# A change to a kernel

A Trainium2 kernel in Tile. Each change is traced through the code before it is run; then its result is given, and at the end why.

## The inputs

From the reference program:

~~~python
D_MODEL = 1024
BATCH = 1
SEQ = 1024
DEPTH = 1
MIX_WIDTH = D_MODEL
ATT_WIDTH = MIX_WIDTH // 2
GMLP_WIDTH = MIX_WIDTH - ATT_WIDTH
ATT_HEAD_DIM = 64
N_ATT_HEADS = ATT_WIDTH // ATT_HEAD_DIM
N_GMLP_GROUPS = 8
GMLP_GROUP_DIM = GMLP_WIDTH // N_GMLP_GROUPS
CHUNK = 128
Q_BLOCK = 128
D_FF = 2816
CONV_WIDTH = 3
EPS = 1e-6
Q_END = ATT_WIDTH
K_END = 2 * ATT_WIDTH
V_END = 3 * ATT_WIDTH
U_END = V_END + GMLP_WIDTH
G_END = U_END + GMLP_WIDTH
IN_COLS = G_END + N_ATT_HEADS
kernel_name = "fox_gmlp_convffn_hybrid"
_drawn_inputs = setup_inputs
def setup_inputs(seed: int = 0) -> dict:
    key = jax.random.key(seed)
    ks = jax.random.split(key, 16)
    f32 = jnp.float32
    x = jax.random.normal(ks[0], (BATCH, SEQ, D_MODEL), f32)
    norm_mix_g = 1.0 + 0.02 * jax.random.normal(ks[1], (DEPTH, D_MODEL), f32)
    w_in = jax.random.normal(ks[2], (DEPTH, D_MODEL, IN_COLS), f32) * D_MODEL ** -0.5
    b_forget = 2.0 + 0.5 * jax.random.normal(ks[3], (DEPTH, N_ATT_HEADS), f32)
    gmlp_norm_g = 1.0 + 0.02 * jax.random.normal(ks[4], (DEPTH, GMLP_WIDTH), f32)
    w_spatial = jax.random.normal(ks[5], (DEPTH, N_GMLP_GROUPS, CHUNK, CHUNK), f32) * CHUNK ** -0.5
    b_spatial = 1.0 + 0.1 * jax.random.normal(ks[6], (DEPTH, N_GMLP_GROUPS, CHUNK), f32)
    w_out = jax.random.normal(ks[7], (DEPTH, MIX_WIDTH, D_MODEL), f32) * MIX_WIDTH ** -0.5
    norm_ffn_g = 1.0 + 0.02 * jax.random.normal(ks[8], (DEPTH, D_MODEL), f32)
    w_up = jax.random.normal(ks[9], (DEPTH, D_MODEL, 2 * D_FF), f32) * D_MODEL ** -0.5
    conv_w = jax.random.normal(ks[10], (DEPTH, CONV_WIDTH, 2 * D_FF), f32) * CONV_WIDTH ** -0.5
    conv_b = 0.01 * jax.random.normal(ks[11], (DEPTH, 2 * D_FF), f32)
    w_down = jax.random.normal(ks[12], (DEPTH, D_FF, D_MODEL), f32) * D_FF ** -0.5
    norm_final_g = 1.0 + 0.02 * jax.random.normal(ks[13], (D_MODEL,), f32)
    return {"x": x, "norm_mix_g": norm_mix_g, "w_in": w_in, "b_forget": b_forget,
            "gmlp_norm_g": gmlp_norm_g, "w_spatial": w_spatial, "b_spatial": b_spatial,
            "w_out": w_out, "norm_ffn_g": norm_ffn_g, "w_up": w_up, "conv_w": conv_w,
            "conv_b": conv_b, "w_down": w_down, "norm_final_g": norm_final_g}
def setup_inputs(seed=0):
    import zlib
    import numpy as np
    out = dict(_drawn_inputs(seed))
    spreads = {}
    factors = {'norm_mix_g': 3.543,
     'gmlp_norm_g': 8.0,
     'norm_ffn_g': 4.552,
     'conv_b': 22.153,
     'norm_final_g': 7.537}
    for name, (base, spread) in spreads.items():
        noise = np.random.default_rng([zlib.crc32(name.encode()), seed]).standard_normal(out[name].shape)
        drawn = base * np.exp(spread * noise) if base else spread * noise
        out[name] = __import__('jax').numpy.asarray(drawn.astype(out[name].dtype))
    for name, factor in factors.items():
        out[name] = (out[name] * factor).astype(out[name].dtype)
    return out
~~~

## The kernel

This version passes the check below. Parts that the changes do not touch are left out, as marked.

~~~python
from contextlib import ExitStack
import concourse.bass as bass
import concourse.tile as tile
from concourse import mybir
from concourse.masks import make_identity
from concourse._compat import with_exitstack
F32 = mybir.dt.float32
F32R = mybir.dt.float32r
BF16 = mybir.dt.bfloat16
AF = mybir.ActivationFunctionType
ALU = mybir.AluOpType
AX = mybir.AxisListType
P = 128
EPS = 1e-6
BIG = 3.0e38
NFF = 22
WARM = 11
FILLS = {(-1, j): 1 for j in (5, 3, 2)} | {(h, s): 1 for h in range(6) for s in ((0, 2, 4) if h == 0 else (1, 4))}
FCFG = ("b", 4, 4)
C_G1, C_BS, C_CW = 0, 8, 16
C_CB = C_CW + 44 * 3
C_N = C_CB + 44
class Line:
    def __init__(self, eng, tc):
        self.eng, self.tc, self.on, self.last = eng, tc, False, None
# ... lines 26 to 31 left out
            def behind(*args, **kw):
                r = f(*args, **kw)
                after(self.tc, r, floor)
                return r
            return behind
        def call(*args, **kw):
            r = f(*args, **kw)
            if self.last is not None:
                after(self.tc, r, self.last)
            self.last = r
            return r
        return call
def after(tc, later, earlier):
    tc.add_manual_dep(later.ins, earlier.ins.name, mybir.DependencyInfo(
        mybir.DependencyClass.NoSync, mybir.DependencyReason.DATA), reason="order")
@with_exitstack
def block_kernel(ctx: ExitStack, tc: tile.TileContext, xT, xtok, wuv, wv0, wv1, wqk, cpk, bfv,
# ... lines 49 to 51 left out
    cst = ctx.enter_context(tc.tile_pool(name="cst", bufs=1))
    sml = ctx.enter_context(tc.tile_pool(name="sml", bufs=4))
    early = tc.alloc_tile_pool(name="early", bufs=1)
    raws = tc.alloc_tile_pool(name="raws", bufs=1, side="right")
    late = tc.alloc_tile_pool(name="late", bufs=1, side="right")
    drm = ctx.enter_context(tc.tile_pool(name="drm", bufs=1, space=bass.MemoryType.DRAM))
    FILL = FILLS
    FTAG, FB, BB = FCFG
    psa = tc.alloc_tile_pool(name="psa", bufs=4, space=bass.MemoryType.PSUM)
    uid = [0]
    def nm(s):
        uid[0] += 1
        return f"{s}_{uid[0]}"
    BUFS = {"x1": 2, "x2": 2, "t3": 1, "t2": 1, "t01": 1, "V": 4, "H": 4, "wy": 2, "gg": 2,
            "pt": 3, "G": 4, "A": 2, "whl": 4, "raw": 4}
    LATE = ("A", "G", "whl", "pt")
    def sb(tag, shape, dt=F32):
        return (raws if tag == "raw" else late if tag in LATE else early).tile(shape, dt, tag=tag, bufs=BUFS[tag], name=nm(tag))
    def bank():
        return psa.tile([P, 512], F32, tag="b", bufs=BB, name=nm("pb"))
    def fbank():
        return psa.tile([P, 512], F32, tag=FTAG, bufs=FB, name=nm("pf"))
    def sbank():
        return psa.tile([P, 512], F32, tag="s", name=nm("ps"))
    def f32(ap):
        return ap.bitcast(F32)
    cp = cst.tile([P, C_N], F32, name="cp")
    g1 = cst.tile([P, 8], F32, name="g1")
    act.dma_start(out=g1, in_=cpk[:, C_G1:C_G1 + 8])
    bs = cp[:, C_BS:C_BS + 8]
    eps = cst.tile([P, 1], F32, name="eps")
    one = cst.tile([P, 1], F32, name="one")
    lim = cst.tile([P, 1], F32, name="lim")
# ... lines 85 to 89 left out
    for _ in range(WARM):
# ... lines 91 to 93 left out
    ident = cst.tile([P, P], F32, name="ident")
    make_identity(nc, ident)
    maskb = cst.tile([P, P], BF16, name="maskb")
# ... lines 97 to 99 left out
    pad = cst.tile([P, 17], F32, name="pad")
    dve.memset(pad, 0.0)
    zf = cst.tile([P, 8, 17], F32, name="zf")
    rstd1 = cst.tile([P, 8], F32, name="rstd1")
    ss1 = cst.tile([P, 8], F32, name="ss1")
    qd = drm.tile([8, 2, 64, 1024], F32, name="qd")
    kd = drm.tile([8, 2, 64, 1024], F32, name="kd")
    rbd = drm.tile([8, P], F32, name="rbd")
    ncr = drm.tile([8, 1024], F32, name="ncr")
    ncd = drm.tile([2, 8, 1024], F32, name="ncd")
    oned = drm.tile([2, 1024], F32, name="oned")
    vd = drm.tile([2, P, 4, 256], F32, name="vd")
    hpd = drm.tile([8, P, 1024], F32, name="hpd")
    h2d = drm.tile([8, P, 1024], F32, name="h2d")
    hx = drm.tile([NFF // 2, 8, P, 512], F32, name="hx")
    rsd = drm.tile([8, 8, P], F32, name="rsd")
    def split_w(src, hl, hi_eng="act", lo_eng="dve"):
        h, l = hl
        if hi_eng == "act":
            act.copy(h, src)
        elif hi_eng == "pool":
            pool.tensor_copy(h, src)
        else:
            dve.tensor_copy(h, src)
        eng = dve if lo_eng == "dve" else pool
        return eng.tensor_tensor(out=l, in0=src, in1=f32(h), op=ALU.subtract)
    gates = {}
    def behind(inst, key):
        if key in gates:
            after(tc, inst, gates[key])
    def xset(tags):
        return [sb(t, [P, 2, 2, 512], F32R) for t in tags]
    RAW = {n: [sb(t, [P, 2, 512]) for t in tags] for n, tags in (
        ("x21", ("V", "V")), ("x11", ("H", "H")), ("x22", ("x1", "x2")), ("x12", ("t3", "t2")))}
    XS = {n: xset(tags) for n, tags in (("B11", ("V", "V")), ("T2", ("H", "H")), ("B21", ("x1", "x2")))}
    def xs(n, hl, k):
        return XS[n][k // 2][:, hl, k % 2, :]
    def x2(n, hl, j):
        return XS[n][j][:, hl, :, :]
    def gk(k):
        return g1[:, k:k + 1]
    def xr(n, k):
        return RAW[n][k // 2][:, k % 2, :]
    def load_x(n, k, row, hf):
        sp.dma_start(out=xr(n, k), in_=xT[row * P:(row + 1) * P, hf * 512:hf * 512 + 512])
    lo, hi = slice(0, 512), slice(512, 1024)
    RTAG = ("wy", "wy", "whl", "whl", "whl", "whl")
    rn = [0]
    def ring(dt=F32R, n=512):
        rn[0] += 1
        return sb(RTAG[(rn[0] - 1) % 6], [P, 2, n], dt)
    def psq(tag):
        return psa.tile([P, 512], F32, tag="b" if tag in "ab" else "s", bufs=4, name=nm("q" + tag))
    def own(n, src, k, row):
        act.activation(xs(n, 0, k), src, AF.Copy, scale=gk(row))
        dve.scalar_tensor_tensor(out=xs(n, 1, k), in0=src, scalar=gk(row), in1=f32(xs(n, 0, k)),
                                 op0=ALU.mult, op1=ALU.subtract)
    def hl_of(n, j, src):
        act.copy(x2(n, 0, j), src)
        dve.tensor_tensor(out=x2(n, 1, j), in0=src, in1=f32(x2(n, 0, j)), op=ALU.subtract)
    tj = sb("G", [P, 2, 2, 512])
    tmp = [[sb("pt", [P, 2, 512]) for _ in range(3)], [sb("t01", [P, 2, 512]), tj[:, 0], tj[:, 1]]]
    ua = [sb("raw", [P, 2, 512]) for _ in range(4)]
    gb = []
    for k in range(4):
        load_x("x11", k, k, 0)
        sp.dma_start(out=ua[k][:, 0, :], in_=wuv[k, :, 0, :])
    sp.dma_start(out=cp, in_=cpk)
    for k in range(4):
        load_x("x21", k, 4 + k, 0)
        sp.dma_start(out=ua[k][:, 1, :], in_=wuv[k, :, 1, :])
    for k in range(4):
        load_x("x12", k, k, 1)
    for k in range(4):
        load_x("x22", k, 4 + k, 1)
    wl = sb("A", [P, 3, 2, 264])
    for k in range(3):
# ... lines 177 to 180 left out
    for p_ in range(2):
        t = sb("G", [P, 2, 2, 512])
        for j in range(2):
            sp.dma_start(out=t[:, j], in_=wuv[2 * p_ + j, :, 2:4, :])
            gb.append(t[:, j])
    vgt = [sb("G", [P, 4, 512]) for _ in range(2)]
    ut = [sb("A", [P, 4, 512]) for _ in range(2)]
    def tsplit(src, gate=None, n=512):
        w = ring(n=n)
        d = split_w(src, (w[:, 0], w[:, 1]))
        if gate:
            behind(d, gate)
        return w
    def tmul(banks, w, n, k, first, apart=False, ms_=range(4), own=True):
        ops = [(m, c) for m in ms_ for c in range(3)]
        for m, c in sorted(ops, key=lambda o: (o[1] > 0, o)) if apart else ops:
            ms = slice(m * P, (m + 1) * P)
            xi, wi = ((0, 0), (0, 1), (1, 0))[c]
            pe.matmul(banks[m], xs(n, xi, k)[:, ms], w[:, wi, :], start=(first and k == 0 and c == 0 and (own or m % 2 == 0)),
                      stop=(k == 3 and c == 2), skip_group_check=True)
    def tprod(banks, src, n, first):
        for k in range(4):
            tmul(banks, tsplit(src(k)), n, k, first)
    def gelu(t, tt):
        act.activation(t, t, AF.Gelu_apprx_tanh, scale=rstd1[:, tt:tt + 1])
    B = [bank() for _ in range(4)]
    S = [sbank() for _ in range(4)]
    act.on = dve.on = True
    for k in range(4):
        own("B11", xr("x11", k), k, k)
        tmul(B, tsplit(ua[k][:, 0, :]), "B11", k, True, apart=(k == 0))
    for k in range(4):
        own("B21", xr("x21", k), k, 4 + k)
        tmul(S, tsplit(ua[k][:, 1, :]), "B21", k, True)
    for m in range(4):
        act.copy(vgt[0][:, m, :], B[m])
    for j in range(2):
        dve.tensor_tensor(out=tmp[j][0], in0=RAW["x11"][j], in1=RAW["x12"][j], op=ALU.subtract)
    def half(banks):
        return [b[:, 0:264] for b in banks]
    def values_low(k):
        for i, n in ((0, "B11"), (1, "B21")):
            tmul(half(B), tsplit(wl[:, k, i, :] if k < 3 else wl3[i], n=264), n, k, i == 0)
    def keep(banks, hf):
        t = ring(F32).rearrange("p a (b c) -> p (a b) c", c=256)
        for m in range(4):
            act.copy(t[:, m, :], banks[m][:, 0:256])
            act.copy(zf[:, 4 * hf + m, 0:8], banks[m][:, 256:264])
        sp.dma_start(out=vd[hf], in_=t)
    def t2_of(j):
        t1, t2, t3 = tmp[j]
        for c in range(2):
            k = 2 * j + c
            act.activation(t3[:, c], xr("x22", k), AF.Copy, scale=gk(4 + k))
            dve.scalar_tensor_tensor(out=t2[:, c], in0=t1[:, c], scalar=gk(k), in1=t3[:, c],
                                     op0=ALU.mult, op1=ALU.add)
    values_low(0)
    t2_of(0)
    values_low(1)
    t2_of(1)
    hl_of("T2", 0, tmp[0][1])
    hl_of("T2", 1, tmp[1][1])
    values_low(2)
    for m in range(4):
        dve.tensor_tensor(out=ut[0][:, m, :], in0=S[m], in1=vgt[0][:, m, :], op=ALU.add)
    values_low(3)
    act.on = dve.on = False
    s2 = []
    def sum23(k):
        a11, a21, a22 = ua[k][:, 0, :], gb[k][:, 0, :], gb[k][:, 1, :]
        s2.append(sb("gg", [P, 512]))
        dve.tensor_tensor(out=a11, in0=a21, in1=a11, op=ALU.add)
        dve.tensor_tensor(out=s2[k], in0=a11, in1=a22, op=ALU.add)
    def sum4(k):
        a12 = ua[k][:, 1, :]
        return pool.tensor_tensor(out=a12, in0=s2[k], in1=a12, op=ALU.add)
    sum23(0)
    sum23(1)
    for k in range(4):
        tmul(S, tsplit(s2[k]), "T2", k, True)
        s4 = sum4(k)
        if k < 2:
            sum23(k + 2)
    keep(B, 0)
    B, S = S, B
    for j in range(2):
        t1, t2, t3 = tmp[j]
        for c in range(2):
            k = 2 * j + c
            dve.scalar_tensor_tensor(out=t3[:, c], in0=xr("x12", k), scalar=gk(k), in1=t3[:, c],
                                     op0=ALU.mult, op1=ALU.subtract)
    XS["B22"] = xset(("t3", "t2"))
    for k in range(4):
        own("B22", xr("x22", k), k, 4 + k)
    XS["T3"] = xset(("x1", "x2"))
    for j in range(2):
        hl_of("T3", j, tmp[j][2])
    for w in gb:
        after(tc, pool.tensor_tensor(out=w[:, 0, :], in0=w[:, 0, :], in1=w[:, 1, :], op=ALU.add), s4)
    tprod(S, lambda k: ua[k][:, 0, :], "T3", True)
    for m in range(4):
        dve.tensor_tensor(out=ut[1][:, m, :], in0=B[m], in1=vgt[0][:, m, :], op=ALU.subtract)
    XS["T1"] = xset(("H", "H"))
    for j in range(2):
        for c in range(2):
            own("T1", tmp[j][0][:, c], 2 * j + c, 2 * j + c)
    xa = [sb("t01", [P, 1024]), sb("pt", [P, 1024])]
    for tt in range(8):
        sp.dma_start(out=xa[tt % 2], in_=xtok[tt * P:(tt + 1) * P, :])
        act.activation(xa[tt % 2], xa[tt % 2], AF.Square, accum_out=ss1[:, tt:tt + 1])
    act.activation(rstd1, ss1, AF.Sqrt, bias=eps[:, 0:1], scale=1.0 / 1024)
    dve.reciprocal(rstd1, rstd1)
    rb = sb("t01", [P, 1024])
    act.dma_start(out=rbd.rearrange("a p -> p a"), in_=rstd1)
    sp.dma_start(out=rb, in_=rbd.rearrange("a b -> (a b)").unsqueeze(0).to_broadcast((P, 1024)))
    tprod(B, lambda k: gb[k][:, 0, :], "T1", True)
    for m in range(4):
        dve.tensor_tensor(out=vgt[1][:, m, :], in0=ut[1][:, m, :], in1=S[m], op=ALU.add)
    for j in range(2):
        t2 = tmp[j][1]
        for c in range(2):
            k = 2 * j + c
            dve.scalar_tensor_tensor(out=t2[:, c], in0=xr("x21", k), scalar=gk(4 + k), in1=t2[:, c],
                                     op0=ALU.mult, op1=ALU.subtract)
    XS["T4"] = xset(("V", "V"))
    for j in range(2):
        hl_of("T4", j, tmp[j][1])
    tprod(S, lambda k: gb[k][:, 1, :], "T4", False)
    wh = []
    for ks in (range(3), (3,)):
        t = sb("G", [P, len(ks), 2, 264])
# ... lines 312 to 314 left out
    for m in range(4):
        dve.tensor_tensor(out=vgt[1][:, m, :], in0=vgt[1][:, m, :], in1=B[m], op=ALU.subtract)
        gelu(ut[0][:, m, :], m)
    tprod(B, lambda k: ua[k][:, 1, :], "B22", False)
    for m in range(4):
        gelu(vgt[1][:, m, :], 4 + m)
        dve.tensor_tensor(out=vgt[0][:, m, :], in0=ut[1][:, m, :], in1=S[m], op=ALU.add)
        gelu(vgt[0][:, m, :], m)
    def product(ps, w, n, first):
        c = 0
        for k in range(4):
            ks = slice(k * P, (k + 1) * P)
            for wi, xi in ((0, 0), (0, 1), (1, 0)):
                pe.matmul(ps, w[:, wi, ks], xs(n, xi, k), start=(first and c == 0), stop=(c == 11),
                          skip_group_check=True)
                c += 1
    class Weights:
        def __init__(self, i):
            self.a, self.b = sb("raw", [P, 2, 512]), sb("raw", [P, 2, 512])
            sp.dma_start(out=self.a, in_=wqk[i, :, 2:4, :])
            sp.dma_start(out=self.b, in_=wqk[i, :, 0:2, :])
            self.w = {}
            self.src = {"A11": self.a[:, 0, :], "A12": self.a[:, 1, :], "A22": self.b[:, 1, :]}
        def split(self, *names):
            for n in names:
                self.w[n] = tsplit(self.src[n])
        def sums(self):
            a11, a21, a22 = self.a[:, 0, :], self.b[:, 0, :], self.b[:, 1, :]
            s2_ = sb("gg", [P, 512])
            pool.tensor_tensor(out=a11, in0=a21, in1=a11, op=ALU.add)
            pool.tensor_tensor(out=s2_, in0=a11, in1=a22, op=ALU.add)
            pool.tensor_tensor(out=a21, in0=a21, in1=a22, op=ALU.add)
            self.src.update({"S3": a11, "S2": s2_, "S1": a21})
        def last_sum(self):
            a12 = self.a[:, 1, :]
            pool.tensor_tensor(out=a12, in0=self.src["S2"], in1=a12, op=ALU.add)
            self.src["S4"] = a12
    gms = cst.tile([P, 64], F32, name="gms")
    def gate_part(hf, t):
        sq = sb("pt", [P, 2, 512])
        act.activation(sq, vgt[hf][:, t:t + 2, :], AF.Square)
        r = gms[:, hf * 32 + t * 8:hf * 32 + t * 8 + 16]
        dve.tensor_reduce(out=r, in_=sq.rearrange("p t (g d) -> p (t g) d", d=64), axis=AX.X, op=ALU.add)
    def gate_norm():
        act.activation(gms, gms, AF.Sqrt, bias=eps[:, 0:1], scale=1.0 / 64)
        dve.reciprocal(gms, gms)
        for hf in (1, 0):
            for t in (0, 2):
                v3 = vgt[hf][:, t:t + 2, :].rearrange("p t (g d) -> p (t g) d", d=64)
                r = gms[:, hf * 32 + t * 8:hf * 32 + t * 8 + 16]
                dve.tensor_tensor(out=v3, in0=v3, in1=r.unsqueeze(2).to_broadcast((P, 16, 64)), op=ALU.mult)
    gate_part(1, 0)
    gate_part(1, 2)
    S = [sbank() for _ in range(4)]
    def values_high(k):
        t = wh[k]
        pool.tensor_tensor(out=t[:, 1, :], in0=t[:, 0, :], in1=t[:, 1, :], op=ALU.add)
        tmul(half(S), tsplit(t[:, 0, :], n=264), "T3", k, True)
        tmul(half(S), tsplit(t[:, 1, :], n=264), "B22", k, False)
    values_high(0)
    values_high(1)
    W = [Weights(0)]
# ... lines 377 to 381 left out
    values_high(3)
    keep(S, 1)
    for m in range(4):
        dve.tensor_tensor(out=ut[1][:, m, :], in0=B[m], in1=ut[1][:, m, :], op=ALU.subtract)
# ... lines 386 to 390 left out
    def q1(i, tag):
        qa = psq(tag)
        xu[i] = sb("pt", [P, 2, 512])
        product(qa, W[i].w["A11"], "B11", True)
        act.copy(xu[i][:, 0, :], qa)
        return qa
    qa = q1(0, "a")
    q2 = psq("a")
    product(q2, W[0].w["A12"], "B21", True)
    def forget():
        c = sb("gg", [P, 512])
        r = sb("gg", [P, 512], F32R)
        bfb = c[:, 136:144]
        tri, ones = r[:, 0:P], r[:, P:2 * P]
        sp.dma_start(out=bfb, in_=bfv.to_broadcast((P, 8)))
        one128 = one[:, 0:1].to_broadcast((P, P))
        act.copy(ones, one128)
        sp.dma_start(out=oned.rearrange("s (t p) -> (s t) p", p=P), in_=f32(ones[0:16, :]))
        dve.scalar_tensor_tensor(out=tri, in0=maskb, scalar=0.0, in1=ident, op0=ALU.is_gt, op1=ALU.add)
        return c, r
    def forget_sums(c, r):
        bfb, z, e = c[:, 136:144], c[:, 144:208], c[:, 208:272]
        tri, ones, lh, ll = r[:, 0:P], r[:, P:2 * P], r[:, 256:320], r[:, 320:384]
        v3 = lambda t: t.rearrange("p (h t) -> p h t", h=8)
        dve.tensor_tensor(out=v3(z), in0=zf[:, :, 0:8].rearrange("p t h -> p h t"),
                          in1=rstd1.unsqueeze(1).to_broadcast((P, 8, 8)), op=ALU.mult)
# ... lines 417 to 419 left out
        act.activation(e, e, AF.Ln, bias=one[:, 0:1])
        dve.tensor_scalar(out=z, in0=z, scalar1=-1.0, scalar2=0.0, op0=ALU.mult, op1=ALU.max)
        dve.tensor_tensor(out=z, in0=z, in1=e, op=ALU.add)
        dve.tensor_copy(lh, z)
        dve.tensor_tensor(out=ll, in0=z, in1=f32(lh), op=ALU.subtract)
        yield
        ps = sbank()
        for o, m in ((64, tri), (128, ones)):
            pe.matmul(ps[:, o:o + 64], m, lh, start=True, stop=False)
            pe.matmul(ps[:, o:o + 64], m, ll, start=False, stop=True)
        whole, run = v3(ps[:, 128:192]), v3(e)
        dve.memset(run[:, :, 0:1], 0.0)
        for tt in range(1, 8):
# ... lines 433 to 441 left out
    tq, tk = sb("G", [P, 2, 1024]), sb("G", [P, 2, 1024])
    def emit(t, dst, i, scale, parts):
        for o in parts:
            dve.scalar_tensor_tensor(out=t[:, 1, o], in0=t[:, 1, o], scalar=scale, in1=rb[:, o],
                                     op0=ALU.mult, op1=ALU.mult)
            act.copy(t[:, 0, o].bitcast(F32R), t[:, 1, o])
            dve.tensor_tensor(out=t[:, 1, o], in0=t[:, 1, o], in1=t[:, 0, o], op=ALU.subtract)
            for j in range(2):
                sp.dma_start(out=dst[2 * i + j].rearrange("s d t -> d s t")[:, :, o], in_=t[j * 64:(j + 1) * 64, :, o])
# ... lines 451 to 464 left out
    def qk_step(i, qa, nxt):
        w, t = W[i], xu[i]
        x1, u2 = t[:, 0, :], t[:, 1, :]
# ... lines 468 to 502 left out
        if i == 3:
            gates["queries"] = d
            emit(tk, kd, i, 1.0, (lo, hi))
        emit(tq, qd, i, -0.125, (hi,))
        return qa
    gg = []
    def gate_gain(hf):
        if not gg:
            gg.append(sb("gg", [P, 512]))
            sp.dma_start(out=gg[0], in_=ggain.to_broadcast((P, 512)))
        for t in (0, 2):
            v = vgt[hf][:, t:t + 2, :]
            behind(dve.tensor_tensor(out=v, in0=v, in1=gg[0].unsqueeze(1).to_broadcast((P, 2, 512)), op=ALU.mult), "queries")
    W[0].split("S2", "S3")
    fsum = forget_sums(*fg)
    next(fsum)
    for i in range(4):
        qa = qk_step(i, qa, nxt_of(i))
    wvr = []
    for k in range(4):
        t = sb("raw", [P, 2, 256])
        sp.dma_start(out=t, in_=wv1[k])
        wvr.append(t)
    w0 = [tsplit(wvr[k].rearrange("p a b -> p (a b)"), "keys" if k < 2 else "queries") for k in range(4)]
    gate_gain(0)
    vgs = [sb("H", [P, 2, 2, 8, 64], F32R) for _ in range(4)]
    def gate_split(hf):
        for c in range(4):
            src = vgt[hf][:, :, c * P:(c + 1) * P].rearrange("p t (g d) -> p g t d", g=2)
            h = vgs[c][:, 0, :, hf * 4:hf * 4 + 4, :]
            l = vgs[c][:, 1, :, hf * 4:hf * 4 + 4, :]
            act.copy(h, src)
            x = dve.tensor_tensor(out=l, in0=src, in1=f32(h), op=ALU.subtract)
            if hf and c > 1:
                behind(x, "keys")
    gate_split(1)
    gate_split(0)
    gates.clear()
    V = []
    def evac_v(tt, hf, ps):
        v = V[tt // 2][:, tt % 2, 4 * hf:4 * hf + 4]
        p3 = ps.rearrange("p (h d) -> p h d", h=4)
        act.activation(v[:, :, 0, :], p3, AF.Copy, scale=rstd1[:, tt:tt + 1])
        dve.scalar_tensor_tensor(out=v[:, :, 1, :], in0=p3, scalar=rstd1[:, tt:tt + 1],
                                 in1=f32(v[:, :, 0, :]), op0=ALU.mult, op1=ALU.subtract)
    def kept(hf):
        t = ring(F32).rearrange("p a (b c) -> p (a b) c", c=256)
        sp.dma_start(out=t, in_=vd[hf])
        for j in range(4):
            if j % 2 == 0:
                V.append(sb("V", [P, 2, 8, 2, 64], F32R))
            evac_v(4 * hf + j, 0, t[:, j, :])
    kept(0)
    sgT = [None] * 4
    order = []
    def seq(m):
        if order:
            after(tc, m, order[0])
        order[:] = [m]
    queued = []
    def sg_load(hf):
        wrs = []
        for kp in range(2):
            wr = sb("raw", [P, 2, 512])
            queued[:] = [sp.dma_start(out=wr, in_=wos[hf, kp])]
            after(tc, queued[0], loads[0])
            wrs += [wr[:, 0, :], wr[:, 1, :]]
        return wrs
    splits = []
    def sg_split(wr, hi="act"):
        w = sb("whl", [P, 2, 512], F32R)
        splits[:] = [split_w(wr, (w[:, 0], w[:, 1]), hi, "pool")]
        return w
    def spatial():
        wr = sb("pt", [P, 8, P])
        sp.dma_start(out=wr, in_=wsp)
        pool.affine_select(out=wr, in_=wr, pattern=[[0, 8], [1, P]], compare_op=ALU.is_ge,
                           fill=0.0, base=0, channel_multiplier=-1)
        ws = [sb("wy", [P, 8, P], F32R) for _ in range(2)]
        act.on = dve.on = True
        split_w(wr, ws)
        act.activation(pad[:, 0:1], eps, AF.Exp)
        for m in range(4):
            evac_v(4 + m, 1, VH[m])
        tmp = [sb("pt", [P, 4, 256]) for _ in range(2)]
        for g in range(8):
            c, j = g // 2, g % 2
            ps = bank()
            pe.matmul(ps, ws[0][:, g, :], vgs[c][:, 0, j], start=True, stop=False)
            pe.matmul(ps, ws[0][:, g, :], vgs[c][:, 1, j], start=False, stop=False)
            m = pe.matmul(ps, ws[1][:, g, :], vgs[c][:, 0, j], start=False, stop=True)
            v3 = lambda t: t.rearrange("p (t d) -> p t d", d=64)
            u = [ut[hf][:, :, g * 64:(g + 1) * 64] for hf in range(2)]
            dve.scalar_tensor_tensor(out=u[0], in0=v3(ps[:, 0:256]), scalar=bs[:, g:g + 1], in1=u[0],
                                     op0=ALU.add, op1=ALU.mult)
            t = tmp[g // 4][:, g % 4, :]
            def second():
                act.activation(t, ps[:, 256:512], AF.Identity, bias=bs[:, g:g + 1])
                x = pool.tensor_tensor(out=u[1], in0=v3(t), in1=u[1], op=ALU.mult)
                after(tc, x, splits[0])
            if g < 7:
                second()
        seq(m)
        return second
    def turn_sg(hf, c, ps):
        if hf == 0:
            sgT[c] = sb("G", [P, 2, 1024], F32R)
        for t in range(4):
            seq(pe.transpose(ps[:, t * P:(t + 1) * P], ut[hf][:, t, c * P:(c + 1) * P], ident))
        return ps
    def sg_o(hf):
        return slice(hf * 512, hf * 512 + 512)
    def sg_hi(hf, c, ps):
        act.copy(sgT[c][:, 0, sg_o(hf)], ps)
    def sg_lo(hf, c, ps):
        dve.tensor_tensor(out=sgT[c][:, 1, sg_o(hf)], in0=ps, in1=f32(sgT[c][:, 0, sg_o(hf)]), op=ALU.subtract)
# ... lines 619 to 626 left out
    S = [sbank() for _ in range(4)]
    def vbank(tt):
        return S[(2, 3, 0, 1)[tt // 2]][:, tt % 2 * 256:tt % 2 * 256 + 256]
    VH, VL = [vbank(4 + m) for m in range(4)], [vbank(m) for m in range(4)]
    a1 = [w0[k][:, :, 0:256] for k in range(4)]
    for k in range(4):
        tmul(VH, a1[k], "T3", k, True, own=False)
    for k in range(4):
        tmul(VL, w0[k][:, :, 256:512], "B21", k, True, own=False)
    for k in range(4):
        pool.tensor_tensor(out=wvr[k][:, 1, :], in0=wvr[k][:, 0, :], in1=wvr[k][:, 1, :], op=ALU.add)
    loads, rows = [None] * 8, [None] * 8
    a2s, b2s = sb("x2", [P, 2, 1024], F32R), sb("x2", [P, 2, 1024], F32R)
    abs_, places = [None] * 8, {}
    def head_loads(h):
        ab = sb("x1", [P, 2, 1024], F32R)
        abs_[h] = ab
        hh = h % 2
        sp.dma_start(out=f32(ab[:, 0, :]), in_=qd[h].rearrange("s d t -> (s d) t"))
        for s in range(2):
            sp.dma_start(out=f32(ab[s * 64:s * 64 + 64, 1, :]), in_=kd[h, 0])
        sp.dma_start(out=f32(a2s[0:64, hh, :]), in_=qd[h, 0])
        if h < 2:
            sp.dma_start(out=f32(a2s[64:66, hh, :]), in_=oned)
        loads[h] = sp.dma_start(out=f32(b2s[0:64, hh, :]), in_=kd[h, 1])
        if h:
            loads[h] = sp.dma_start(out=f32(b2s[64:66, hh, :]), in_=ncd[:, h, :])
        rows[h] = sml.tile([P, 8], F32, tag="rs", name=nm("rs"))
    head_loads(0)
    for k in range(4):
        tmul(VL, a1[k], "B11", k, False)
    for m in range(4):
        evac_v(m, 1, VL[m])
    kept(1)
    for k in range(4):
        tmul(VH, tsplit(wvr[k][:, 1, :], n=256), "B22", k, False)
    whs, wrs = [], sg_load(0)
    for s in range(2):
        after(tc, sp.dma_start(out=ncd[s].rearrange("h (t p) -> (h t) p", p=P), in_=sums[1 + s]), queued[0])
    sp.dma_start(out=f32(b2s[64:66, 0, :]), in_=ncd[:, 0, :])
    for k in range(2):
        whs.append(sg_split(wrs[k], "pool"))
    second = spatial()
    head_loads(1)
    for c in range(4):
        ps = turn_sg(0, c, sbank())
        sg_hi(0, c, ps)
        sg_lo(0, c, ps)
# ... lines 675 to 680 left out
    TTAG = [("gg", "gg"), ("wy", "wy"), ("t2", "H"), ("t3", "H")]
    exs = []
    def row_tail(h):
        p, hh, rs = h // 2, h % 2, rows[h]
        ptr = bank()
        rt = idr[0:8, 640 + P * hh:640 + P * (hh + 1)]
        seq(pe.transpose(ptr[0:8, 0:P], rs, ident))
        act.copy(rt, ptr[0:8, 0:P])
        act.dma_start(out=rsd[h], in_=rt)
        sp.dma_start(out=attF[p][hh * 64:hh * 64 + 64, 1, :],
                     in_=rsd[h].rearrange("a b -> (a b)").unsqueeze(0).to_broadcast((64, 1024)))
    def pair_half(p, o):
        if attT[p] is None:
            attT[p] = sb("A" if p < 2 else "G", [P, 2, 1024], F32R)
        f, t = attF[p], attT[p]
        if p < 3:
            pool.tensor_tensor(out=f[:, 0, o], in0=f[:, 0, o], in1=f[:, 1, o], op=ALU.mult)
            pool.tensor_copy(t[:, 0, o], f[:, 0, o])
            pool.tensor_tensor(out=t[:, 1, o], in0=f[:, 0, o], in1=f32(t[:, 0, o]), op=ALU.subtract)
        else:
            dve.tensor_tensor(out=f[:, 0, o], in0=f[:, 0, o], in1=f[:, 1, o], op=ALU.mult)
            act.copy(t[:, 0, o], f[:, 0, o])
            dve.tensor_tensor(out=t[:, 1, o], in0=f[:, 0, o], in1=f32(t[:, 0, o]), op=ALU.subtract)
    psa.release()
    psa = tc.alloc_tile_pool(name="psb", bufs=4, space=bass.MemoryType.PSUM, reuse_waits="tile")
    def place():
        return psa.tile([P, 1024], F32, tag="L", bufs=2, name=nm("pl"))
# ... lines 708 to 710 left out
    def logits_mm(h, j, ps):
        A, B, A2, B2 = abs_[h][:, 0, :], abs_[h][:, 1, :], a2s[0:66, h % 2, :], b2s[0:66, h % 2, :]
        n = (j + 1) * P
        qs = slice(j * P, (j + 1) * P)
        for c in range(0, n, 512):
            e = min(n, c + 512)
            seq(pe.matmul(ps[:, c:e], A[:, qs], B[:, c:e], start=True, stop=False))
            seq(pe.matmul(ps[:, c:e], A2[:, qs], B2[:, c:e], start=False, stop=True))
        return ps
    def logits_min(h, j, ps):
# ... lines 721 to 726 left out
        mn = sml.tile([P, 1], F32, tag="mn", name=nm("mn"))
# ... lines 728 to 734 left out
    def logits_exp(h, j, mn):
        t = places[h, j // 2][j % 2]
        exs.append(act.activation(t, t, AF.Exp, bias=mn, scale=-1.0, accum_out=rows[h][:, j:j + 1]))
        return exs[-1]
    def logits(h, j):
        logits_exp(h, j, logits_min(h, j, logits_mm(h, j, place())))
# ... lines 741 to 780 left out
        for hf in range(2):
# ... lines 782 to 786 left out
                hs = sb("raw", [P, 512])
# ... lines 788 to 803 left out
            wr = sb("raw", [P, 1024])
            after(tc, sp.dma_start(out=wr, in_=woa[k]), loads[6])
            if k < 2:
                w = [sb("whl", [P, 2, 512], F32R) for _ in range(2)]
            else:
                t = sb("G", [P, 2, 1024], F32R)
# ... lines 810 to 815 left out
    STEPS = [[(h, i, 2 * c) for i in (3, 2, 1, 0) for c in range(i + 1)] for h in range(8)]
    STEPS = [s[n:n + 2] for s in STEPS for n in range(0, 10, 2)]
    NEXT = (((7,), ()), ((6,), ()), ((5,), (4,)), ((3,), (2,)), ((1,), (0,)))
    def fill(key):
        for _ in range(FILL.get(key, 0)):
            next(filler, None)
# ... lines 822 to 837 left out
    act.on = dve.on = False
    act.last = dve.last = None
# ... lines 840 to 858 left out
        last, due = due, []
# ... lines 860 to 885 left out
    ss2 = cst.tile([P, 8], F32, name="ss2")
    early.release()
    psa.release()
    psa = tc.alloc_tile_pool(name="psc", bufs=4, space=bass.MemoryType.PSUM, reuse_waits="tile")
    upl = tc.alloc_tile_pool(name="upl", bufs=1, reuse_waits="tile")
    xtp = tc.alloc_tile_pool(name="xtp", bufs=1, reuse_waits="tile")
    g2b = xtp.tile([P, 1024], F32, name="g2b")
    sp.dma_start(out=g2b, in_=g2r.to_broadcast((P, 1024)))
    XB = {}
    def xb_tile(pool_, n):
        XB[n] = pool_.tile([P, 2, 4, 512], F32R, tag="x" + n, bufs=1, name="x" + n)
    for n in ("B11", "B21", "T2", "T3"):
        xb_tile(upl, n)
    def ut_(pool_, tag, shape, dt, bufs):
        return pool_.tile(shape, dt, tag=tag, bufs=bufs, name=nm(tag))
    xt = {n: xtp.tile([P, 4, 512], F32, tag="xt" + n, name="xt" + n) for n in ("B11", "B21", "B22")}
    AHEAD = 2
    split_of = {}
    def upw_a(i):
        wr = sb("raw", [P, 2, 512])
# ... lines 906 to 909 left out
        def split(names):
            for n in names:
                t = ut_(upl, "wha", [P, 2, 512], F32R, 4)
                split_of[n] = split_w(wr[:, ("A11", "A12").index(n), :], (t[:, 0], t[:, 1]))
                behind(split_of[n], "sums" if i < AHEAD else "hg")
                out[n] = t
            return out
        return out, split
    def upw_b(i, out, inplace=False):
        a11, a12 = out["ra"][:, 0, :], out["ra"][:, 1, :]
        wr = sb("raw", [P, 2, 512])
# ... lines 921 to 933 left out
        src = {"A22": a22, "S1": s[0], "S2": s[1], "S3": s[2], "S4": s[3]}
        def split(names):
            for n in names:
                t = ut_(upr, "whb", [P, 2, 512], F32R, 6)
                behind(split_w(src[n], (t[:, 0], t[:, 1])), "sums")
                out[n] = t
            return out
# ... lines 941 to 943 left out
    def wmm(tt, hf, ps, ks_):
        ts_ = slice(tt * P, (tt + 1) * P)
        for k in ks_:
            w = wo[k][hf]
            pe.matmul(ps, attT[k][:, 0, ts_], w[:, 0, :], start=(k == 0), stop=False)
            pe.matmul(ps, attT[k][:, 0, ts_], w[:, 1, :], start=False, stop=False)
            pe.matmul(ps, attT[k][:, 1, ts_], w[:, 0, :], start=False, stop=(k == 3))
    def hload(tt):
        h2[tt] = sb("pt", [P, 1024])
        sp.dma_start(out=h2[tt], in_=hpd[tt])
    def hadd(tt, hf, ps):
        o = slice(hf * 512, hf * 512 + 512)
        dve.tensor_tensor(out=h2[tt][:, o], in0=ps, in1=h2[tt][:, o], op=ALU.add)
    def norm2(tt):
        xn[tt] = ut_(xtp, "xn", [P, 1024], F32, 2)
        r = ss2[:, tt:tt + 1]
        act.activation(xn[tt], h2[tt], AF.Square, accum_out=r)
        act.activation(r, r, AF.Sqrt, bias=eps[:, 0:1], scale=1.0 / 1024)
        dve.reciprocal(r, r)
        dve.scalar_tensor_tensor(out=xn[tt], in0=h2[tt], scalar=r, in1=g2b, op0=ALU.mult, op1=ALU.mult)
        sp.dma_start(out=h2d[tt], in_=h2[tt])
    def lo_of(n, c, src):
        dve.tensor_tensor(out=XB[n][:, 1, :, c], in0=src, in1=f32(XB[n][:, 0, :, c]), op=ALU.subtract)
    def hl_of(n, c, src):
        act.copy(XB[n][:, 0, :, c], src)
        lo_of(n, c, src)
# ... lines 970 to 985 left out
        t3 = ut_(xtp, "t3", [P, 4, P], F32, 1)
        t2 = ut_(xtp, "t2", [P, 4, P], F32, 1)
# ... lines 988 to 995 left out
    WA = [upw_a(i) for i in range(AHEAD)]
    W = [WA[0][1](("A11", "A12"))]
    first = (0, 4, 1, 5)
    banks8 = {(tt, hf): (bank() if hf == 0 else sbank()) for tt in first for hf in range(2)}
    for hf in range(2):
# ... lines 1001 to 1003 left out
    WB = [upw_b(0, W[0], True), upw_b(1, W[1], True)]
# ... lines 1005 to 1007 left out
        for hf in range(2):
# ... lines 1009 to 1020 left out
    upr = tc.alloc_tile_pool(name="upr", bufs=1, side="right", reuse_waits="tile")
    for n in ("T1", "T4", "B22"):
        xb_tile(upr, n)
    def product(ps, w, xb, first, last):
        n = 0
        for k in range(4):
            ks = slice(k * P, (k + 1) * P)
            for wi, xi in ((0, 0), (0, 1), (1, 0)):
                pe.matmul(ps, w[:, wi, ks], xb[:, xi, k, :], start=(first and n == 0), stop=(n == 11),
                          skip_group_check=True)
                n += 1
    def psq(tag):
        return psa.tile([P, 512], F32, tag="b" if tag in "ab" else "s", bufs=4, name=nm("q" + tag))
# ... lines 1034 to 1043 left out
    def late_sum(n, src):
        for j in range(2):
            k = slice(2 * j, 2 * j + 2)
            act.copy(XB[n][:, 0, k, :], xt[src][:, k, :])
            dve.tensor_tensor(out=XB[n][:, 1, k, :], in0=xt[src][:, k, :], in1=f32(XB[n][:, 0, k, :]), op=ALU.subtract)
# ... lines 1049 to 1052 left out
    HID = [None] * NFF
    def up_a(i, w):
        qa = psq("a")
        x1 = ut_(pst_[0], "u", [P, 512], F32, 5)
        ha = ut_(pst_[0], "h", [P, 1024], F32, 3)
        product(qa, w["A11"], XB["B11"], True, True)
        act.copy(x1, qa)
        return qa, x1, ha
    def up_a2(i, w, st):
        qa, x1, ha = st
        product(qa, w["A12"], XB["B21"], False, True)
        act.copy(ha[:, 0:512], qa)
    def conv(h, c, ch):
        w = [cp[:, C_CW + ch * 3 + t:C_CW + ch * 3 + t + 1] for t in range(3)]
        act.activation(c, h, AF.Identity, bias=cp[:, C_CB + ch:C_CB + ch + 1], scale=w[2])
        dve.scalar_tensor_tensor(out=c[:, 1:1024], in0=h[:, 0:1023], scalar=w[1], in1=c[:, 1:1024],
                                 op0=ALU.mult, op1=ALU.add)
        dve.scalar_tensor_tensor(out=c[:, 2:1024], in0=h[:, 0:1022], scalar=w[0], in1=c[:, 2:1024],
                                 op0=ALU.mult, op1=ALU.add)
    LATE = 2
    pend = []
    def late_hs(p_, st):
# ... lines 1075 to 1077 left out
        def sums(d):
# ... lines 1079 to 1085 left out
            sp.dma_start(out=o0, in_=hx[p_, 1])
            def last(m):
                after(tc, dve.tensor_tensor(out=o0, in0=e0, in1=o0, op=ALU.add), m)
                sp.dma_start(out=hx[p_, 6], in_=o0)
# ... lines 1090 to 1092 left out
    def pair_sums(p_, e, o):
        def sums(d):
            s = [ut_(pst_[0], "hs", [P, 512], F32, 3) for _ in range(4)]
            m = dve.tensor_tensor(out=s[0], in0=e[:, 512:1024], in1=o[:, 512:1024], op=ALU.add)
            if d is not None:
                after(tc, m, d)
            dve.tensor_tensor(out=s[1], in0=s[0], in1=e[:, 0:512], op=ALU.add)
            dve.tensor_tensor(out=s[2], in0=e[:, 0:512], in1=e[:, 512:1024], op=ALU.add)
            dve.tensor_tensor(out=s[3], in0=s[1], in1=o[:, 0:512], op=ALU.add)
            for j in range(4):
                sp.dma_start(out=hx[p_, 3 + j], in_=s[j])
        pend.append(sums)
    def up_b(i, w, st, early_a2, nxt, fin):
        qa, x1, ha = st
# ... lines 1107 to 1172 left out
    pst_ = [tc.alloc_tile_pool(name="pst", bufs=1, reuse_waits="tile")]
    def waited(i):
        x1 = ut_(pst_[0], "u", [P, 512], F32, 5)
        ha = ut_(pst_[0], "h", [P, 1024], F32, 3)
        act.copy(x1, ahead[2 * i])
        dve.tensor_tensor(out=ha[:, 0:512], in0=ahead[2 * i + 1], in1=x1, op=ALU.add)
        return None, x1, ha
# ... lines 1180 to 1209 left out
    dn = tc.alloc_tile_pool(name="dn", bufs=1, reuse_waits="tile")
    NP = NFF // 2
    gfb = dn.tile([P, 1024], F32, name="gfb")
    ssf = dn.tile([P, 8, 2], F32, name="ssf")
    banks = [psa.tile([P, 512], F32, tag="b" if j < 4 else "s", bufs=4, name="k%d" % j) for j in range(8)]
    RING = {"xr": (upl, "sg", 4), "xh": (upl, "wha", 4), "wh": (upr, "whb", 6)}
    def dt_(tag, shape, dt):
        p_, t, n = RING[tag]
        return ut_(p_, t, shape, dt, n)
# ... lines 1219 to 1224 left out
    XI = {"A11": 0, "A12": 1, "A22": 2, "S1": 3, "S2": 4, "S3": 5, "S4": 6}
    def wload(p_, b):
        sp.dma_start(out=wd[p_][:, b, :], in_=wdn[(2 * p_ + b // 2) * P:(2 * p_ + b // 2 + 1) * P, (b % 2) * 512:(b % 2) * 512 + 512])
    def dprod(xn_, wsrc, bk, first, wb=None, tail=1):
        def prep(p_):
            xr = dt_("xr", [P, 512], F32)
            sp.dma_start(out=xr, in_=hx[p_, XI[xn_]])
            if wb is not None:
                wload(p_, wb)
            xh = dt_("xh", [P, 2, 512], F32R)
            split_w(xr, (xh[:, 0], xh[:, 1]))
            src = wsrc(p_)
            wh = dt_("wh", [P, 2, 512], F32R)
            split_w(src, (wh[:, 0], wh[:, 1]))
            return xh, wh
        def step(m, p_, xh, wh):
            ms = slice(m * P, (m + 1) * P)
            for n, (xi, wi) in enumerate(((0, 0), (0, 1), (1, 0))):
                pe.matmul(banks[bk + m], xh[:, xi, ms], wh[:, wi, :], start=(first and p_ == 0 and n == 0),
                          stop=(p_ == NP - 1 and n == 2), skip_group_check=True)
# ... lines 1245 to 1252 left out
    def blk(b):
        return lambda p_: wd[p_][:, b, :]
    def t1(p_):
        d = wd[p_]
        dve.tensor_tensor(out=d[:, 0, :], in0=d[:, 0, :], in1=d[:, 1, :], op=ALU.subtract)
        return d[:, 0, :]
    def t2(p_):
        d = wd[p_]
        dve.tensor_tensor(out=d[:, 0, :], in0=d[:, 3, :], in1=d[:, 0, :], op=ALU.add)
        return d[:, 0, :]
    def t3(p_):
        d = wd[p_]
        dve.tensor_tensor(out=d[:, 1, :], in0=d[:, 3, :], in1=d[:, 1, :], op=ALU.subtract)
        return d[:, 1, :]
    def t4(p_):
        d = wd[p_]
        dve.tensor_tensor(out=d[:, 2, :], in0=d[:, 0, :], in1=d[:, 2, :], op=ALU.subtract)
        return d[:, 2, :]
    lo, hi = slice(0, 512), slice(512, 1024)
    dprod("A11", blk(0), 0, True, 0)
    x1, x3, u2 = ([t[:, m, :] for m in range(4)] for t in big)
# ... lines 1274 to 1277 left out
    for tt in range(8):
        y[tt] = dn.tile([P, 1024], F32, name="y%d" % tt)
# ... lines 1280 to 1307 left out
    def gain(tt, half):
        dve.tensor_tensor(out=y[tt][:, half], in0=y[tt][:, half], in1=gfb[:, half], op=ALU.mult)
        b = ssf[:, tt, 0 if half is lo else 1:1 if half is lo else 2]
        dve.tensor_scalar(out=b, in0=b, scalar1=1.0 / 1024, scalar2=EPS, op0=ALU.mult, op1=ALU.add)
# ... lines 1312 to 1358 left out
def kernel(**inputs):
# ... lines 1360 to 1364 left out
    args = {n: nc.dram_tensor(n, a.shape, mybir.dt.from_np(a.dtype), kind="ExternalInput").ap()
            for n, a in arrays.items()}
    args["out"] = nc.dram_tensor("out", (1024, 1024), F32, kind="ExternalOutput").ap()
# ... lines 1368 to 1372 left out
~~~

## The check

Each version is built for the chip and then run in the instruction-level simulator with its race detector on. The run must end, and the outputs must be finite and agree with the reference within bounds. A version can fail by a data race, a semaphore race, a deadlock, NaN or inf, wrong values, a read of memory that it has not written, or a refusal by the build. The simulator fills memory that was never written with NaN and refuses most reads of bytes that still belong to an earlier tile. Tile gives a tile its slot at its first write; tiles of one tag take their slots in the order in which the code first writes them, while other ready work may be reordered; a deadlock over slots is found when the kernel is built.

## Change 1, to the kernel above

~~~diff
--- before.py
+++ after.py
@@ -149,7 +149,7 @@
         rn[0] += 1
         return sb(RTAG[(rn[0] - 1) % 6], [P, 2, n], dt)
     def psq(tag):
-        return psa.tile([P, 512], F32, tag="b" if tag in "ab" else "s", bufs=4, name=nm("q" + tag))
+        return psa.tile([P, 512], F32, tag="s" if tag in "ab" else "b", bufs=4, name=nm("q" + tag))
     def own(n, src, k, row):
         act.activation(xs(n, 0, k), src, AF.Copy, scale=gk(row))
         dve.scalar_tensor_tensor(out=xs(n, 1, k), in0=src, scalar=gk(row), in1=f32(xs(n, 0, k)),
@@ -244,7 +244,6 @@
     for m in range(4):
         dve.tensor_tensor(out=ut[0][:, m, :], in0=S[m], in1=vgt[0][:, m, :], op=ALU.add)
     values_low(3)
-    act.on = dve.on = False
     s2 = []
     def sum23(k):
         a11, a21, a22 = ua[k][:, 0, :], gb[k][:, 0, :], gb[k][:, 1, :]
@@ -253,33 +252,40 @@
         dve.tensor_tensor(out=s2[k], in0=a11, in1=a22, op=ALU.add)
     def sum4(k):
         a12 = ua[k][:, 1, :]
-        return pool.tensor_tensor(out=a12, in0=s2[k], in1=a12, op=ALU.add)
-    sum23(0)
-    sum23(1)
-    for k in range(4):
-        tmul(S, tsplit(s2[k]), "T2", k, True)
-        s4 = sum4(k)
-        if k < 2:
-            sum23(k + 2)
-    keep(B, 0)
-    B, S = S, B
-    for j in range(2):
+        dve.tensor_tensor(out=a12, in0=s2[k], in1=a12, op=ALU.add)
+    def third(j):
         t1, t2, t3 = tmp[j]
         for c in range(2):
             k = 2 * j + c
             dve.scalar_tensor_tensor(out=t3[:, c], in0=xr("x12", k), scalar=gk(k), in1=t3[:, c],
                                      op0=ALU.mult, op1=ALU.subtract)
-    XS["B22"] = xset(("t3", "t2"))
-    for k in range(4):
-        own("B22", xr("x22", k), k, 4 + k)
-    XS["T3"] = xset(("x1", "x2"))
+        if not j:
+            XS["B22"] = xset(("t3", "t2"))
+        for c in range(2):
+            own("B22", xr("x22", 2 * j + c), 2 * j + c, 4 + 2 * j + c)
+        if not j:
+            XS["T3"] = xset(("x1", "x2"))
+        hl_of("T3", j, tmp[j][2])
+    sum23(0)
+    sum23(1)
+    tmul(S, tsplit(s2[0]), "T2", 0, True)
+    tmul(S, tsplit(s2[1]), "T2", 1, True)
+    for k in (2, 3):
+        sum4(k - 2)
+        sum23(k)
+        tmul(S, tsplit(s2[k]), "T2", k, True)
+    keep(B, 0)
+    B, S = S, B
     for j in range(2):
-        hl_of("T3", j, tmp[j][2])
+        third(j)
+        for k in (2 * j, 2 * j + 1):
+            tmul(S, tsplit(ua[k][:, 0, :]), "T3", k, True)
+    act.on = dve.on = False
+    act.last = dve.last = None
+    for m in range(4):
+        dve.tensor_tensor(out=ut[1][:, m, :], in0=B[m], in1=vgt[0][:, m, :], op=ALU.subtract)
     for w in gb:
-        after(tc, pool.tensor_tensor(out=w[:, 0, :], in0=w[:, 0, :], in1=w[:, 1, :], op=ALU.add), s4)
-    tprod(S, lambda k: ua[k][:, 0, :], "T3", True)
-    for m in range(4):
-        dve.tensor_tensor(out=ut[1][:, m, :], in0=B[m], in1=vgt[0][:, m, :], op=ALU.subtract)
+        dve.tensor_tensor(out=w[:, 0, :], in0=w[:, 0, :], in1=w[:, 1, :], op=ALU.add)
     XS["T1"] = xset(("H", "H"))
     for j in range(2):
         for c in range(2):
@@ -294,6 +300,8 @@
     act.dma_start(out=rbd.rearrange("a p -> p a"), in_=rstd1)
     sp.dma_start(out=rb, in_=rbd.rearrange("a b -> (a b)").unsqueeze(0).to_broadcast((P, 1024)))
     tprod(B, lambda k: gb[k][:, 0, :], "T1", True)
+    sum4(2)
+    sum4(3)
     for m in range(4):
         dve.tensor_tensor(out=vgt[1][:, m, :], in0=ut[1][:, m, :], in1=S[m], op=ALU.add)
     for j in range(2):
@@ -365,7 +373,7 @@
                 dve.tensor_tensor(out=v3, in0=v3, in1=r.unsqueeze(2).to_broadcast((P, 16, 64)), op=ALU.mult)
     gate_part(1, 0)
     gate_part(1, 2)
-    S = [sbank() for _ in range(4)]
+    S = [bank() for _ in range(4)]
     def values_high(k):
         t = wh[k]
         pool.tensor_tensor(out=t[:, 1, :], in0=t[:, 0, :], in1=t[:, 1, :], op=ALU.add)
@@ -423,7 +431,7 @@
         dve.tensor_copy(lh, z)
         dve.tensor_tensor(out=ll, in0=z, in1=f32(lh), op=ALU.subtract)
         yield
-        ps = sbank()
+        ps = bank()
         for o, m in ((64, tri), (128, ones)):
             pe.matmul(ps[:, o:o + 64], m, lh, start=True, stop=False)
             pe.matmul(ps[:, o:o + 64], m, ll, start=False, stop=True)
@@ -546,7 +554,7 @@
         dve.scalar_tensor_tensor(out=v[:, :, 1, :], in0=p3, scalar=rstd1[:, tt:tt + 1],
                                  in1=f32(v[:, :, 0, :]), op0=ALU.mult, op1=ALU.subtract)
     def kept(hf):
-        t = ring(F32).rearrange("p a (b c) -> p (a b) c", c=256)
+        t = sb("G", [P, 4, 256]) if hf else ring(F32).rearrange("p a (b c) -> p (a b) c", c=256)
         sp.dma_start(out=t, in_=vd[hf])
         for j in range(4):
             if j % 2 == 0:
@@ -573,16 +581,18 @@
         w = sb("whl", [P, 2, 512], F32R)
         splits[:] = [split_w(wr, (w[:, 0], w[:, 1]), hi, "pool")]
         return w
-    def spatial():
+    def spatial_weights():
         wr = sb("pt", [P, 8, P])
         sp.dma_start(out=wr, in_=wsp)
         pool.affine_select(out=wr, in_=wr, pattern=[[0, 8], [1, P]], compare_op=ALU.is_ge,
                            fill=0.0, base=0, channel_multiplier=-1)
         ws = [sb("wy", [P, 8, P], F32R) for _ in range(2)]
+        split_w(wr, ws)
+        return ws
+    def spatial():
         act.on = dve.on = True
-        split_w(wr, ws)
         act.activation(pad[:, 0:1], eps, AF.Exp)
-        for m in range(4):
+        for m in range(2):
             evac_v(4 + m, 1, VH[m])
         tmp = [sb("pt", [P, 4, 256]) for _ in range(2)]
         for g in range(8):
@@ -602,6 +612,8 @@
                 after(tc, x, splits[0])
             if g < 7:
                 second()
+            if g in (0, 1):
+                evac_v(6 + g, 1, VH[2 + g])
         seq(m)
         return second
     def turn_sg(hf, c, ps):
@@ -632,7 +644,7 @@
     for k in range(4):
         tmul(VH, a1[k], "T3", k, True, own=False)
     for k in range(4):
-        tmul(VL, w0[k][:, :, 256:512], "B21", k, True, own=False)
+        tmul(VL, a1[k], "B11", k, True, own=False)
     for k in range(4):
         pool.tensor_tensor(out=wvr[k][:, 1, :], in0=wvr[k][:, 0, :], in1=wvr[k][:, 1, :], op=ALU.add)
     loads, rows = [None] * 8, [None] * 8
@@ -654,10 +666,11 @@
         rows[h] = sml.tile([P, 8], F32, tag="rs", name=nm("rs"))
     head_loads(0)
     for k in range(4):
-        tmul(VL, a1[k], "B11", k, False)
+        tmul(VL, w0[k][:, :, 256:512], "B21", k, False)
+    kept(1)
+    ws = spatial_weights()
     for m in range(4):
         evac_v(m, 1, VL[m])
-    kept(1)
     for k in range(4):
         tmul(VH, tsplit(wvr[k][:, 1, :], n=256), "B22", k, False)
     whs, wrs = [], sg_load(0)
~~~

### Trace

1. The diff in order.
 - First `psq`: tags "a"/"b" move from PSUM tag "b" to "s", the others the other way.
 - The `act.on = dve.on = False` after `values_low(3)` goes; the chain now runs through both `third` calls, then `act.last = dve.last = None`.
 - `sum4` moves from `pool` to `dve`; `third(j)` interleaves B22 and T3 by j; T2 and T3 products are reordered; the `gb` sums move to `dve`.
 - `sum4(2)`, `sum4(3)` move after the T1 product.
 - `S = [bank()...]` for values_high, and `ps = bank()` in `forget_sums`.
 - `kept(1)` takes tag "G" instead of a ring tile.
 - `spatial_weights` is split out of `spatial` and called before the VH B22 splits; two of the four VH evacuations move into the g loop.
 - VL takes B11 first and B21 second; `kept(1)` comes before the VL evacuations.

2. PSUM tags. After `B, S = S, B`, B holds the "s" tiles and S the "b" tiles. The last read of the "b" tiles is `vgt[0]... in1=S[m]`, before `S = [bank()...]`. The "s" tiles are last read in `ut[1]... in0=B[m]`, before `q1(0, "a")` now takes an "s" slot. Old tiles are read before their successors in code order, so no circular wait appears here. Most of `qk_step` is left out; the exchange of two tags of four slots each is symmetric in the printed lines.

3. Is the "gg" tag, two slots, safe with `sum4` on DVE? s2[0] and s2[1] fill both. Trip k=2 runs `sum4(0)`, the last reader of s2[0], and then `sum23(2)` writes s2[2]. Trip k=3 does the same with s2[1] and s2[3]. `sum4(2)` and `sum4(3)` read s2[2] and s2[3] before Weights or `forget` asks for "gg". The value `ua[k][:, 1, :]` is complete before `tprod(B, lambda k: ua[k][:, 1, :], "B22", False)`. All operands are fp32 in SBUF, which VectorE accepts. Closed.

4. `third(0)` creates both B22 tiles while `RAW["x12"][1]` is still to be read. The slot is bound at first write: B22[1] is first written by `own("B22", ..., 2, ...)` in `third(1)`, after the x12 reads there. T3[0] goes to "x1" once x22[0] is read by `own` for k=0,1, and T3[1] to "x2" after k=2,3. `xs("T3", hl, k)` uses tile k//2, so trips k=0,1 need only `third(0)`. The DVE and ACT chains follow that order, and the ACT evacuations in `keep(B, 0)` precede the T3 start on the same tiles. No cycle.

5. `vgt[1]` wants a "G" slot that tj may still hold; tj's last read is `hl_of("T4", 1, ...)`, later in code. Could a chain force the wrong order? The chain is off before that point, so the T4 work can go first. The `gb` sums lose their `after(..., s4)`; that edge only ordered the queue, and data dependencies through `w` remain.

6. VL: with `own=False`, `start` falls on the even m at k==0, c==0, now in the B11 call with `first=True`; the B21 call passes False. Odd m finds cleared bits in the same bank, and the PE writes PSUM in issue order. The Trainium skill's PSUM page says a matmul without first_mm overwrites where the bit is clear. The sum is the same.

7. `kept(1)`: the [P, 4, 256] fp32 tile is 4096 bytes per partition, within a "G" slot of 8192. Its DMA writes all of it before `evac_v`. The V tiles for tt 4..7 are created there, before VH needs them. Fine by itself, but `ring()` is no longer called, so `rn` lags by one afterwards.

8. Which tags do the later `tsplit` calls now get? Ring calls, counted: B11 and B21 8; values_low 8, making 16; T2 20; keep 21; T3 25; T1 29; T4 33; B22 37; values_high 45; `keep(S, 1)` 46. Each Weights has seven split sources, A11, A12, A22, S1 to S4; some split calls are left out, but one split per source for four weights gives 28, making 74. `w0` is 75..78, index (rn-1)%6 = 2,3,4,5: all "whl". `kept(0)` is 79, index 0: "wy". Before the change `kept(1)` was 80, index 1, "wy", and the four VH splits were 81..84, all "whl".

9. After the change the VH splits are 80..83: indices 1,2,3,4. So `tsplit(wvr[0][:, 1, :], n=256)` is a "wy" tile. In general only a start at index 2 keeps four consecutive splits out of "wy".

10. "wy" has 2 slots. First writes in code order: the `kept(0)` tile, then `ws[0]`, `ws[1]` in `spatial_weights()`, then the k=0 VH split. The `kept(0)` tile is released after its four `evac_v`; then `ws[0]` and `ws[1]` hold both slots. The k=0 VH split must wait until one of them is released.

11. When are they released? Their last readers are `pe.matmul(ps, ws[0][:, g, :], ...)` and `ws[1][:, g, :]` at g=7. Can the PE reach g=7 without the VH split? `bank()` has 4 slots, so g=0..3 may start, but g=4 needs a bank that an earlier g has given up. Bank g=0 is read by `dve.scalar_tensor_tensor(out=u[0], in0=v3(ps[:, 0:256]), ...)`.

12. Is that DVE read free to run? `spatial` begins with `act.on = dve.on = True`, and `call` does `after(self.tc, r, self.last)`. The first chained DVE operations are those of `evac_v(4, 1, VH[0])` and `evac_v(5, 1, VH[1])`; the g=0 read is ordered behind them. Those read VH[0] and VH[1], so they follow all earlier writes of these tiles, among them `tmul(VH, tsplit(wvr[k][:, 1, :], n=256), "B22", k, False)` at k=0.

13. The circle: VH split k=0 waits for `ws`; `ws` waits for g=7; g=4..7 wait for banks; the banks wait for chained DVE reads; those wait for `evac_v(4)`; and that waits for VH split k=0. Before the change `ws` was first written after the VH splits, which were also in "whl", so the circle did not exist.

14. Remaining: the interleaved `evac_v(6 + g, 1, VH[2 + g])` reads other S banks than `spatial`'s "b" tiles, and all rows of V are written before use. Nothing else there.

15. Weighing: the forecast is a deadlock over "wy" slots, found at build time and independent of schedule, since the first-write order in a tag is fixed. The doubt is the hidden split count: had the VH splits started at index 2, the circle would vanish. Seven products for four weights gives index 1. No data fault was found ahead of it.

Verdict before the run: it deadlocks (chance of passing: 12 in 100).

### Result

The version deadlocked.

~~~text
DeadlockException: Deadlock detected!
Tile wy_211_1941 (needed by I-1942, InstTensorCopy from kernel.py::119) is waiting for a slot of tag 'wy' of pool 'early' (bufs=2); all of that tag's slots are held by wy_209_1929, wy_210_1930.
Tile pb_225_2053 (needed by I-2054, InstMatmult from kernel.py::601) is waiting for a slot of tag 'b' of pool 'psa' (bufs=4); all of that tag's slots are held by pb_221_2021, pb_222_2030, pb_223_2039, pb_224_2046.
Tile whl_218_2011 (needed by I-2012, InstTensorCopy from kernel.py::121) is waiting for a slot of tag 'whl' of pool 'late' (bufs=4); all of that tag's slots are held by whl_212_1956, whl_213_1971, whl_214_1986, whl_217_2008.
Tile raw_260_2218 (needed by I-2219, InstDMACopy from kernel.py::801) is waiting for a slot of tag 'raw' of pool 'raws' (bufs=4); all of that tag's slots are held by raw_181_1692, raw_215_2001, raw_216_2003, raw_253_2186.
Tile x1_275_2287 (needed by I-2288, InstDMACopy from kernel.py::657) is waiting for a slot of tag 'x1' of pool 'early' (bufs=2); all of that tag's slots are held by x1_203_1858, x1_229_2079.
If the tiles on a line above must be live at the same time, raise bufs= for their tag or give some of them another tag.
  line 1381, in kernel: with tile.TileContext(nc) as tc:
~~~

## Trying a fix

Steps 9 to 13 found it. wy_211_1941 is the k=0 VH split; wy_209_1929 and wy_210_1930 are ws[0] and ws[1]; pb_225_2053 is the g=4 bank, behind pb_221 to pb_224. A repair can restore the ring position that kept(1) no longer advances, keeping its "G" tile.

~~~diff
--- before.py
+++ after.py
@@ -556,4 +556,5 @@
     def kept(hf):
         t = sb("G", [P, 4, 256]) if hf else ring(F32).rearrange("p a (b c) -> p (a b) c", c=256)
+        rn[0] += hf
         sp.dma_start(out=t, in_=vd[hf])
         for j in range(4):
~~~

Skipping one ring position for hf=1 puts the VH splits at indices 2 to 5, all "whl", as before the change. They wait only for w0, released by the VH and VL products, so no split needs ws to end first. No space is added. The "whl" and "raw" lines then look like consequences. The remaining risk is another circle or a value fault in the reordered work that this deadlock hid, especially around the "G" tile and left-out lines. Chance of passing: 83 in 100.

The patched version passed the check.

The pass confirms that one skipped ring turn cures the fault; the patched version was not run on a chip. It adds no ordering edge and gives up no part of the change, "G" tile and early `spatial_weights()` included. "They wait only for w0" holds for the slots alone: the splits also read what the Pool sums write into `wvr[k][:, 1, :]`. Fixed tags for the VH splits would be another place to mend.

## Why change 1 failed

The rule is that "wy" has two slots, bound at first write in code order; it comes from the code's `BUFS` and the check. The passing kernel was protected twice: `kept(1)` used a ring turn, which put all four VH splits in "whl", and `ws` was written after these splits.

On a chip. The build stops while the instructions are being ordered, so no program exists and nothing reaches a chip.

The trace in hindsight. The forecast was right. Steps 8 to 13 decided it, step 9 naming the tile. Step 8 took the 28 Weights splits partly from left-out lines; the message settles the count up to a multiple of six, which is all that the tag depends on, since the waiting "wy" split is followed by three "whl" tiles. Step 11's limit of four banks is confirmed by the message's line for tag 'b'. Step 2's swap of PSUM tags also leaned on left-out lines of `qk_step`; the patched version keeps the swap and passed.

To carry over. When a change removes or adds a call to a helper that hands out tags in rotation, recount the tag of every later caller. Then check whether a tile moved earlier already fills the tag that the shifted caller now needs.
